# Prologue conditioning sums on two alternating accumulator pairs, and the first hidden-state chunk of the feed-forward sub-layer moved into the layer-norm loop

A Trainium2 kernel in raw Bass, reviewed for correctness before it was run.

## The reference

~~~python
import math
import jax, jax.numpy as jnp
from jax import lax
import numpy as np
D_MODEL = 2048
BATCH = 1
SEQ = 256
DEPTH = 2
D_MIX = D_MODEL
RET_HEADS = 4
RET_DIM = D_MIX // 4
RET_HEAD_DIM = RET_DIM // RET_HEADS
RET_CHUNK = 128
ROPE_BASE = 10000.0
HG_HEADS = 4
HG_DIM = D_MIX // 4
HG_HEAD_DIM = HG_DIM // HG_HEADS
HG_CHUNK = 64
M_DIM = D_MIX - RET_DIM - HG_DIM
M_HEAD_DIM = 64
M_HEADS = M_DIM // M_HEAD_DIM
M_GROUPS = 2
M_STATE = 128
M_CONV = 4
M_CHUNK = 128
M_CONV_DIM = M_DIM + 2 * M_GROUPS * M_STATE
D_FF = 4 * D_MODEL
DEEPNORM_ALPHA = (2 * DEPTH) ** 0.25
DEEPNORM_BETA = (8 * DEPTH) ** -0.25
LN_EPS = 1e-5
RMS_EPS = 1e-6
N_ADA = 6
IN_SPLITS = (RET_DIM, RET_DIM, RET_DIM, RET_DIM,
             HG_DIM, HG_DIM, HG_DIM, HG_DIM,
             M_DIM, M_CONV_DIM, M_HEADS)
IN_COLS = 4 * RET_DIM + 4 * HG_DIM + M_DIM + M_CONV_DIM + M_HEADS
kernel_name = "hymba_style_ret_hgrn2_ssd_deepnorm_adaln"
def layer_norm(x, g, b):
    xf = x.astype(jnp.float32)
    mu = jnp.mean(xf, axis=-1, keepdims=True)
    var = jnp.mean(jnp.square(xf - mu), axis=-1, keepdims=True)
    return ((xf - mu) * lax.rsqrt(var + LN_EPS) * g + b).astype(x.dtype)
def rms_norm(x):
    xf = x.astype(jnp.float32)
    return xf * lax.rsqrt(jnp.mean(jnp.square(xf), axis=-1, keepdims=True) + RMS_EPS)
def rotary(positions):
    inv_freq = 1.0 / (ROPE_BASE ** jnp.linspace(0.0, 1.0, RET_HEAD_DIM // 2, dtype=jnp.float32))
    ang = positions[..., None].astype(jnp.float32) * inv_freq
    return jnp.cos(ang)[:, :, None, :], jnp.sin(ang)[:, :, None, :]
def apply_rotary(t, cos, sin):
    half = t.shape[-1] // 2
    t1, t2 = t[..., :half], t[..., half:]
    return jnp.concatenate([t1 * cos - t2 * sin, t1 * sin + t2 * cos], axis=-1)
def chunked_scalar_decay(q, k, v, log_a, chunk):
    b, l, h, n = q.shape
    p = v.shape[-1]
    nc = l // chunk
    q = q.reshape(b, nc, chunk, h, n)
    k = k.reshape(b, nc, chunk, h, n)
    v = v.reshape(b, nc, chunk, h, p)
    cum = jnp.cumsum(log_a.astype(jnp.float32).reshape(b, nc, chunk, h), axis=2)
    mask = jnp.tril(jnp.ones((chunk, chunk), bool))[None, None, :, :, None]
    seg = cum[:, :, :, None, :] - cum[:, :, None, :, :]
    decay = jnp.exp(jnp.where(mask, seg, -jnp.inf))
    scores = jnp.einsum('bcihn,bcjhn->bcijh', q, k) * decay
    y_intra = jnp.einsum('bcijh,bcjhp->bcihp', scores, v)
    k_end = k * jnp.exp(cum[:, :, -1:, :] - cum)[..., None]
    states = jnp.einsum('bcjhn,bcjhp->bchnp', k_end, v)
    chunk_decay = jnp.exp(cum[:, :, -1, :])
    def step(s, inp):
        st, dc = inp
        return dc[..., None, None] * s + st, s
    s0 = jnp.zeros((b, h, n, p), jnp.float32)
    _, s_prev = lax.scan(step, s0, (jnp.moveaxis(states, 1, 0), jnp.moveaxis(chunk_decay, 1, 0)))
    s_prev = jnp.moveaxis(s_prev, 0, 1)
    y_inter = jnp.einsum('bcihn,bchnp->bcihp', q * jnp.exp(cum)[..., None], s_prev)
    return (y_intra + y_inter).reshape(b, l, h, p)
def chunked_vector_decay(q, k, v, log_f, chunk):
    b, l, h, dk = q.shape
    dv = v.shape[-1]
    nc = l // chunk
    def to_chunks(t):
        return jnp.moveaxis(t.reshape(b, nc, chunk, *t.shape[2:]), 1, 0)
    mask = jnp.tril(jnp.ones((chunk, chunk), bool))[None, :, :, None, None]
    def step(state, inp):
        qc, kc, vc, gc = inp
        cum = jnp.cumsum(gc, axis=1)
        rel = jnp.exp(jnp.where(mask, cum[:, :, None] - cum[:, None], -jnp.inf))
        scores = jnp.einsum('bihd,bjhd,bijhd->bijh', qc, kc, rel)
        y = (jnp.einsum('bijh,bjhv->bihv', scores, vc)
             + jnp.einsum('bihd,bhdv->bihv', qc * jnp.exp(cum), state))
        total = cum[:, -1]
        state = (jnp.exp(total)[..., None] * state
                 + jnp.einsum('bjhd,bjhv->bhdv', kc * jnp.exp(total[:, None] - cum), vc))
        return state, y
    s0 = jnp.zeros((b, h, dk, dv), jnp.float32)
    _, y = lax.scan(step, s0, (to_chunks(q), to_chunks(k), to_chunks(v),
                               to_chunks(log_f.astype(jnp.float32))))
    return jnp.moveaxis(y, 0, 1).reshape(b, l, h, dv)
def retention(q, k, v, g, positions):
    b, l, _ = q.shape
    q = q.reshape(b, l, RET_HEADS, RET_HEAD_DIM)
    k = k.reshape(b, l, RET_HEADS, RET_HEAD_DIM)
    v = v.reshape(b, l, RET_HEADS, RET_HEAD_DIM)
    cos, sin = rotary(positions)
    q = apply_rotary(q, cos, sin)
    k = apply_rotary(k, cos, sin) * (RET_HEAD_DIM ** -0.5)
    log_gamma = jnp.log(1.0 - jnp.exp2(-5.0 - jnp.arange(RET_HEADS, dtype=jnp.float32)))
    log_a = jnp.broadcast_to(log_gamma, (b, l, RET_HEADS))
    o = rms_norm(chunked_scalar_decay(q, k, v, log_a, RET_CHUNK))
    return jax.nn.silu(g.astype(jnp.float32)) * o.reshape(b, l, RET_DIM)
def hgrn2(q, f_raw, i, g, lb, norm_w):
    b, l, _ = q.shape
    f = lb + (1.0 - lb) * jax.nn.sigmoid(f_raw.astype(jnp.float32))
    log_f = jnp.log(f)
    k = 1.0 - f
    shp = (b, l, HG_HEADS, HG_HEAD_DIM)
    o = chunked_vector_decay(q.reshape(shp), k.reshape(shp), i.reshape(shp), log_f.reshape(shp), HG_CHUNK)
    o = rms_norm(o).reshape(b, l, HG_DIM) * norm_w
    return o * jax.nn.silu(g.astype(jnp.float32))
def causal_conv(u, w, bias):
    out = lax.conv_general_dilated(u, w.astype(u.dtype)[:, None, :], window_strides=(1,),
                                   padding=[(M_CONV - 1, 0)],
                                   dimension_numbers=('NWC', 'WIO', 'NWC'),
                                   feature_group_count=u.shape[-1])
    return out + bias
def mamba2(z, xbc, dt_raw, conv_w, conv_b, dt_bias, a_log, d_skip, norm_w):
    b, l, _ = z.shape
    xbc = jax.nn.silu(causal_conv(xbc, conv_w, conv_b))
    xs, bm, cm = jnp.split(xbc, [M_DIM, M_DIM + M_GROUPS * M_STATE], axis=-1)
    xs = xs.reshape(b, l, M_HEADS, M_HEAD_DIM)
    rep = M_HEADS // M_GROUPS
    bm = jnp.repeat(bm.reshape(b, l, M_GROUPS, M_STATE), rep, axis=2)
    cm = jnp.repeat(cm.reshape(b, l, M_GROUPS, M_STATE), rep, axis=2)
    dt = jax.nn.softplus(dt_raw.astype(jnp.float32) + dt_bias)
    a = -jnp.exp(a_log.astype(jnp.float32))
    y = chunked_scalar_decay(cm, bm, xs * dt[..., None], dt * a, M_CHUNK)
    y = y + xs * d_skip[:, None]
    y = y.reshape(b, l, M_DIM) * jax.nn.silu(z.astype(jnp.float32))
    y = rms_norm(y.reshape(b, l, M_GROUPS, M_DIM // M_GROUPS)).reshape(b, l, M_DIM)
    return y * norm_w
def hybrid_mixer(h, positions, lb, w_in, w_out, hg_norm_w, conv_w, conv_b, dt_bias, a_log, d_skip, m_norm_w):
    proj = h @ w_in
    idx = [int(s) for s in np.cumsum(IN_SPLITS)[:-1]]
    rq, rk, rv, rg, hq, hf, hi, hg, mz, mxbc, mdt = jnp.split(proj, idx, axis=-1)
    o_ret = retention(rq, rk, rv, rg, positions)
    o_hg = hgrn2(hq, hf, hi, hg, lb, hg_norm_w)
    o_m = mamba2(mz, mxbc, mdt, conv_w, conv_b, dt_bias, a_log, d_skip, m_norm_w)
    o = jnp.concatenate([o_ret, o_hg, o_m], axis=-1).astype(h.dtype)
    return o @ w_out
def setup_inputs(seed: int = 0) -> dict:
    key = jax.random.key(seed)
    ks = jax.random.split(key, 20)
    f32 = jnp.float32
    nrm = lambda k, shp, s: jax.random.normal(k, shp, f32) * s
    dt0 = jnp.exp(jax.random.uniform(ks[12], (DEPTH, M_HEADS), f32, math.log(1e-3), math.log(1e-1)))
    return {
        "x": nrm(ks[0], (BATCH, SEQ, D_MODEL), 1.0),
        "c": nrm(ks[1], (BATCH, D_MODEL), 1.0),
        "positions": jnp.tile(jnp.arange(SEQ, dtype=jnp.int32)[None], (BATCH, 1)),
        "lb_logits": nrm(ks[2], (DEPTH, HG_DIM), 0.1),
        "w_in": nrm(ks[3], (DEPTH, D_MODEL, IN_COLS), D_MODEL ** -0.5),
        "w_out": nrm(ks[4], (DEPTH, D_MIX, D_MODEL), D_MIX ** -0.5 * DEEPNORM_BETA),
        "w_ada": nrm(ks[5], (DEPTH, D_MODEL, N_ADA * D_MODEL), 0.3 * D_MODEL ** -0.5),
        "b_ada": nrm(ks[6], (DEPTH, N_ADA * D_MODEL), 0.02),
        "ln_g": 1.0 + nrm(ks[7], (DEPTH, 2, D_MODEL), 0.02),
        "ln_b": nrm(ks[8], (DEPTH, 2, D_MODEL), 0.02),
        "hg_norm_w": 1.0 + nrm(ks[9], (DEPTH, HG_DIM), 0.02),
        "m_conv_w": nrm(ks[10], (DEPTH, M_CONV, M_CONV_DIM), M_CONV ** -0.5),
        "m_conv_b": nrm(ks[11], (DEPTH, M_CONV_DIM), 0.02),
        "m_dt_bias": dt0 + jnp.log(-jnp.expm1(-dt0)),
        "m_a_log": jnp.log(jax.random.uniform(ks[13], (DEPTH, M_HEADS), f32, 1.0, 16.0)),
        "m_d": 1.0 + nrm(ks[14], (DEPTH, M_HEADS), 0.02),
        "m_norm_w": 1.0 + nrm(ks[15], (DEPTH, M_DIM), 0.02),
        "w1": nrm(ks[16], (DEPTH, D_MODEL, D_FF), D_MODEL ** -0.5),
        "w2": nrm(ks[17], (DEPTH, D_FF, D_MODEL), D_FF ** -0.5 * DEEPNORM_BETA),
    }
def reference(x, c, positions, lb_logits, w_in, w_out, w_ada, b_ada, ln_g, ln_b, hg_norm_w,
              m_conv_w, m_conv_b, m_dt_bias, m_a_log, m_d, m_norm_w, w1, w2):
    p = jax.nn.softmax(lb_logits.astype(jnp.float32), axis=0)
    lbs = jnp.cumsum(p, axis=0) - p[0]
    cond = jax.nn.silu(c)
    for l in range(DEPTH):
        ada = (cond @ w_ada[l] + b_ada[l])[:, None, :]
        sh_m, sc_m, g_m, sh_f, sc_f, g_f = jnp.split(ada, N_ADA, axis=-1)
        h = x * (1.0 + sc_m) + sh_m
        y = hybrid_mixer(h, positions, lbs[l], w_in[l], w_out[l], hg_norm_w[l], m_conv_w[l],
                         m_conv_b[l], m_dt_bias[l], m_a_log[l], m_d[l], m_norm_w[l])
        x = layer_norm(DEEPNORM_ALPHA * x + (1.0 + g_m) * y, ln_g[l, 0], ln_b[l, 0])
        h = x * (1.0 + sc_f) + sh_f
        y = jnp.square(jax.nn.relu(h @ w1[l])) @ w2[l]
        x = layer_norm(DEEPNORM_ALPHA * x + (1.0 + g_f) * y, ln_g[l, 1], ln_b[l, 1])
    return x
_drawn_inputs = setup_inputs
def setup_inputs(seed=0):
    import zlib
    import numpy as np
    out = dict(_drawn_inputs(seed))
    spreads = {}
    factors = {'lb_logits': 5.962, 'hg_norm_w': 8.0, 'm_conv_b': 5.687, 'm_d': 8.0, 'm_norm_w': 7.327}
    for name, (base, spread) in spreads.items():
        noise = np.random.default_rng([zlib.crc32(name.encode()), seed]).standard_normal(out[name].shape)
        drawn = base * np.exp(spread * noise) if base else spread * noise
        out[name] = __import__('jax').numpy.asarray(drawn.astype(out[name].dtype))
    for name, factor in factors.items():
        out[name] = (out[name] * factor).astype(out[name].dtype)
    return out
~~~

## The kernel before

This version passed the check below.

Parts that the change does not touch are left out, as marked.

~~~python
import math
from contextlib import ExitStack
import numpy as np
import concourse.bass as bass
from concourse import mybir
ALU = mybir.AluOpType
ACT = mybir.ActivationFunctionType
AX = mybir.AxisListType
F32 = mybir.dt.float32
F32R = mybir.dt.float32r
BF16 = mybir.dt.bfloat16
I32 = mybir.dt.int32
ds = bass.ds
P = 128
D = 2048
SEQ = 256
DEPTH = 2
KT = D // P
DFF = 4 * D
IN_COLS = 6672
UW = 1024
RAW_SLOTS, W_SLOTS = 8, 4
PRO_SLOTS = 16
AHEAD = 2
ADA_LAG = 4
NPASS = 25
NUNIT = NPASS * KT
FF0 = 9
POOL_END = FF0 * KT - RAW_SLOTS
BY_POOL = [n for n in range(7, POOL_END) if n % 4 == 3 or (n % 4 == 1 and 2 <= n // KT < 4)]
POOL_UNITS = len(BY_POOL)
GROUPS = 4
ALPHA = (2 * DEPTH) ** 0.25
LN_EPS, RMS_EPS = 1e-5, 1e-6
COL0 = [2048, 3072, 5120, 6144, 0, 1024, 4096]
OUT_ORDER = [4, 5, 6, 7, 0, 1, 2, 3] + list(range(8, 16))
TWO_PI = 2 * math.pi
# ... lines 38 to 40 left out
MAGIC = 1.5 * 2.0 ** 23
K_ID, K_ML, K_TRI, K_DG = 0, 128, 128 + 9 * 128, 128 + 9 * 128 + 384
K_KEEP = K_DG + 1024
K_LM, K_FREQ = K_KEEP, K_KEEP + 1024
K_ALL = K_FREQ + 64
T_C, T_HGW, T_CB, T_MNW, T_CW, T_LB = 192, 208, 216, 240, 256, 352
LINKS = {"act": 0, "dve": 65, "pool": 7}
# ... lines 48 to 71 left out
def hybrid_trunk(nc, x, c, positions, lb_logits, w_in, w_out, w_ada, b_ada, ln_g, ln_b, hg_norm_w,
                 m_conv_w, m_conv_b, m_dt_bias, m_a_log, m_d, m_norm_w, w1, w2, consts, out):
    with ExitStack() as ctx:
# ... lines 75 to 83 left out
        X = sb("X", [P, 2, D])
# ... lines 85 to 90 left out
        RAW = sb("RAW", [P, RAW_SLOTS, UW])
        WH = sb("WH", [P, W_SLOTS, UW], F32R)
        WL = sb("WL", [P, W_SLOTS, UW], F32R)
        ADR = sb("ADR", [P, 2, UW])
        ACC = sb("ACC", [P, UW])
        K = sb("K", [P, K_KEEP])
        LM = sb("LM", [P, 8 * P], BF16)
        COS = sb("COS", [P, 2, 64])
        SIN = sb("SIN", [P, 2, 64])
        PT = sb("PT", [P, 360])
        ADA = sb("ADA", [P, DEPTH * 96])
        CT = sb("CT", [P, KT])
        LBT = sb("LBT", [P, DEPTH * 4])
        OML = sb("OML", [P, DEPTH * 4])
        MD = sb("MD", [P, DEPTH * 16])
        DTB = sb("DTB", [16, DEPTH])
        NA = sb("NA", [16, DEPTH])
        SC = sb("SC", [P, 2, KT])
        SH = sb("SH", [P, 2, KT])
        GC = sb("GC", [P, KT])
        GCh = sb("GCh", [P, KT], F32R)
        GCl = sb("GCl", [P, KT], F32R)
        IDR = sb("IDR", [P, P], F32R)
# ... lines 114 to 122 left out
        BN = sb("BN", [P, 2, 4, 6])
        MV = sb("MV", [P, 2, 2])
        NMR = sb("NMR", [P, 2])
        RV = sb("RV", [P, 8])
        RR = sb("RR", [P, 8])
        RA = sb("RA", [P, 8])
        SSQ = sb("SSQ", [P, 8])
        DTR = sb("DTR", [P, 2, 16])
        DTC = sb("DTC", [P, 2, 2, 16])
        CROSSK = sb("CROSSK", [P, P])
        AL1 = sb("AL1", [P, 1])
        IDLE = sb("IDLE", [P, 4])
        ACT_IDLE = sb("ACT_IDLE", [P, 1])
        SM = sb("SM", [P, P])
        SX = sb("SX", [P, P])
        w_at = place["at"]
        KB = 1024
        def W(name, kb, shape, dt=F32):
            return sb(name, shape, dt, at=w_at + kb * KB)
        XS = W("XS", 0, [P, 2, 1024])
        QT = W("QT", 8, [P, 4, SEQ])
        KTt = W("KTt", 12, [P, 4, SEQ])
        LF = W("LF", 16, [P, 2, 512])
        V = W("V", 20, [P, 2, 512])
        SG = W("SG", 24, [P, 2, 512])
        MS = W("MS", 28, [P, 8, P])
# ... lines 149 to 152 left out
        E, EQ = E2[:, 0], EQ2[:, 0]
        U = sb("U", [P, 8, SEQ], at=t2h_at + 8 * KB)
        CV = sb("CV", [P, 8, SEQ], at=t2l_at + 8 * KB)
        XD = sb("XD", [P, 2, 1024], at=t2h_at + 8 * KB)
        BU = W("BU", 4, [P, 4, SEQ])
        BC = W("BC", 8, [P, 4, SEQ])
        CB2 = W("CB2", 12, [P, 4, SEQ])
        SB = W("SB", 12, [P, 2, 384])
        DTW = [sb(f"DTW{i}", [16, SEQ], at=w_at + (28 + i) * KB) for i in range(4)]
        CUM = sb("CUM", [16, SEQ], at=t2l_at + 14 * KB)
        DTT = sb("DTT", [16, SEQ], at=t2l_at + 15 * KB)
        MW = sb("MW", [P, 2, 2, 384], at=t2l_at + 8 * KB)
        QK = W("QK", 20, [P, 2, 1024])
# ... lines 166 to 168 left out
        RSG = W("RSG", 12, [P, 2, 512])
        RQT = sb("RQT", [P, 4, SEQ], at=t2h_at + 8 * KB)
        RKT = sb("RKT", [P, 4, SEQ], at=t2h_at + 12 * KB)
        SR = sb("SR", [P, 4, 384], at=t2l_at + 8 * KB)
        RO = W("RO", 28, [P, 2, 512])
        ZS = W("ZS", 20, [P, 2, 1024])
        JUNK = W("JUNK", 16, [P, 8, P])
        TX = W("TX", 0, [P, 4, SEQ])
        TM = {1: W("TM1", 20, [P, 4, SEQ]), 2: W("TM2", 8, [P, 4, SEQ])}
        TM[3] = TM[2]
        HJ = W("HJ", 0, [P, P])
        GB = W("GB", 8, [P, D])
        LNG = W("LNG", 16, [P, D])
        LNB = W("LNB", 24, [P, D])
        R = W("R", 0, [P, 2, 512])
        SQ = W("SQ", 4, [P, 2, 512])
        Y4 = W("Y4", 0, [P, 4, 512])
        ACC2 = W("ACC2", 24, [P, UW])
        RAW2 = sb("RAW2", [P, PRO_SLOTS - RAW_SLOTS, UW], at=t2h_at)
        ST = W("ST", 0, [P, 3, P])
        LMs = W("LMs", 8, [P, 1024])
        FREQ = W("FREQ", 12, [P, 64])
        POSI = sb("POSI", [P, 2], I32, at=w_at + 13 * KB)
        POSF = W("POSF", 14, [P, 2])
        ANG = W("ANG", 16, [P, 2, 64])
        RND = W("RND", 17, [P, 2, 64])
        S2 = W("S2", 18, [P, 2, 64])
        E16 = W("E16", 19, [P, KT])
        LX = W("LX", 20, [P, 8])
        LMX = W("LMX", 21, [P, 4])
        AL = W("AL", 22, [16, DEPTH])
        PB = [ctx.enter_context(nc.psum_tensor(f"PB{i}", [P, 512], F32)) for i in range(8)]
        class Signal:
            def __init__(self, name, per=0, first=0):
                self.sem = ctx.enter_context(nc.semaphore(name))
# ... lines 204 to 213 left out
        ada_in = [Signal(f"ada_in{i}", 16 * 96) for i in range(2)]
        ada_mac = Signal("ada_mac", 192, 64 + 2)
        ada_sum = Signal("ada_sum", 12, 4)
        ada_cols = Signal("ada_cols", 12, 4)
        x_last = Signal("x_last", 4)
# ... lines 219 to 325 left out
        HG_O = [(2, 8), (2, 11), (2, 14), (3, 4), (3, 8), (3, 11), (3, 14), (4, 4)]
        CONV = [(3, 4), (3, 5), (3, 7), (3, 8), (3, 10), (3, 11), (3, 13), (3, 14)]
        HG_EARLY = (1, 5)
        M_CUM, M_ARG = [3, 4, 5, 6, 7, 8, 10, 11], [4, 5, 6, 7, 8, 9, 11, 12]
        M_MUL, M_Y = [5, 6, 7, 8, 9, 10, 12, 13], [6, 7, 8, 9, 11, 12, 13, 14]
# ... lines 331 to 362 left out
        def _(sp):
            def ada_load(count, unit, row, col):
                sp.wait_ge(ada_mac.sem, count(unit + 1))
                sp.dma_start(ADR[:, unit % 2, :], w_ada_r[ds(row, P), ds(col, UW)]
                             ).then_inc(ada_in[unit % 2].sem, 16)
# ... lines 368 to 374 left out
            for a in range(64):
                if a >= PRO_SLOTS:
                    sp.wait_ge(ada_mac.sem, a - PRO_SLOTS + 3)
                dst, arrived = pro_slot(a)
                sp.dma_start(dst, w_ada_r[(a % 16) * P:(a % 16 + 1) * P, (a // 16) * UW:(a // 16 + 1) * UW]
# ... lines 380 to 409 left out
            for ch in range(4):
                sp.wait_ge(x_ready.sem, x_ready.at(DEPTH - 1, 4 + ch + 1))
                cols = slice(ch * 512, (ch + 1) * 512)
                sp.dma_start(out_r[:, :, cols], X[:, :, cols]).then_inc(out_done.sem, 16)
            sp.wait_ge(out_done.sem, 16 * 4)
        @block.gpsimd
        def _(pool):
# ... lines 417 to 420 left out
            pool.memset(IDLE[:, :], 0.0)
            pool.memset(SSQ[:, :], 1.0).then_inc(ada_mac.sem, 2)
            pool.dma_start(X[:, :, :], x_r).then_inc(pro_x.sem, 16)
            pool.wait_ge(pro_x.sem, 16)
# ... lines 425 to 554 left out
        def _(act):
# ... lines 556 to 575 left out
            act.wait_ge(pro_T.sem, 1)
            act.activation(PT[:, :], PB[0][:, 0:360], ACT.Copy).then_inc(pro_pt.sem, 1)
            act.wait_ge(pro_pt.sem, 1)
            act.activation(E16[:, :], PT[:, T_C:T_C + KT], ACT.Exp, scale=-1.0).then_inc(pro_act.sem, 1)
            act.wait_ge(pro_in.sem, 16 * 7)
            act.activation(AL[:, :], AL[:, :], ACT.Exp).then_inc(pro_act.sem, 1)
            act.wait_ge(pro_dve.sem, 1)
            act.activation(LX[:, :], LX[:, :], ACT.Exp).then_inc(pro_act.sem, 1)
            act.wait_ge(pro_dve.sem, 2)
            act.activation(SIN[:, :, :], ANG[:, :, :], ACT.Sin).then_inc(pro_act.sem, 1)
            act.activation(S2[:, :, :], ANG[:, :, :], ACT.Sin, scale=0.5).then_inc(pro_act.sem, 1)
            def hi_split(layer, n, m, loads_before, w=UW):
                act.wait_ge(raw_in[m % RAW_SLOTS].sem, raw_in[0].at(layer, (loads_before + 1) * 16))
                act.wait_ge(unit_done.sem, unit_done.at(layer, n + 1) - W_SLOTS)
                act.activation(WH[:, m % W_SLOTS, 0:w], RAW[:, m % RAW_SLOTS, 0:w], ACT.Copy
                               ).then_inc(hi_done.sem, 1)
            def t_out(tt_, src, k, dst, hi_sig, scale, bias):
                for j in range(2):
                    s = scale[:, j:j + 1] if scale is not None else 1.0
                    b = bias[:, j:j + 1] if bias is not None else 0.0
                    cols = src[:, j * SEQ:(j + 1) * SEQ]
                    act.activation(tt_[:, (k + j) % 4, :], cols, ACT.Identity, bias=b, scale=s)
                    act.activation(dst[:, j, :], cols, ACT.Identity, bias=b, scale=s).then_inc(hi_sig.sem, 1)
            def h_chunk(layer, s, ch):
                if ch == 0:
                    act.wait_ge(cols_set.sem, cols_set.at(layer, s + 1))
                for b in (2 * ch, 2 * ch + 1):
# ... lines 603 to 605 left out
                    act.wait_ge(xT.sem, xT.at(layer, 8 * s + b + 1))
                    t_out(TX, work(s * FF0, b % 4), kt, HTh[:, kt:kt + 2, :], hT_hi, SC[:, s, kt:kt + 2],
                          SH[:, s, kt:kt + 2])
            def t2_chunk(layer, which, p, banks, kt0, count0, weights=None):
                act.wait_ge(t2_T.sem, t2_T.at(layer, which))
                for i, b in enumerate(banks):
                    kt, k = kt0 + 2 * i, count0 + 2 * i
                    if k >= 6:
                        act.wait_ge(t2_ready.sem, t2_ready.at(layer, k - 2))
                    t_out(TM[which], work(p, b), k, T2h[:, kt:kt + 2, :], t2_hi,
                          None if weights is None else weights[:, 2 * i:2 * i + 2], None)
            def rsqrt(layer, k, cols):
                act.wait_ge(rs_in.sem, rs_in.at(layer, k))
                act.activation(RA[:, 0:cols], RV[:, 0:cols], ACT.Sqrt).then_inc(rs_act.sem, 1)
            def layer_norm_rows(layer, s):
                rsqrt(layer, 4 + s, 2)
                act.wait_ge(rs_out.sem, rs_out.at(layer, 4 + s))
                for ch in range(1, 4):
                    for r in range(2):
                        xc = X[:, r, ch * 512:(ch + 1) * 512]
                        ins = act.activation(xc, xc, ACT.Identity, bias=NMR[:, r:r + 1], scale=RR[:, r:r + 1])
                    ins.then_inc(ln_norm.sem, 1)
            def gate_rows(layer, k, p, parts):
                act.wait_ge(g_bc.sem, g_bc.at(layer, k))
                for i, b in enumerate(parts):
                    ins = act.activation(GB[:, b * 512:(b + 1) * 512], work(p, i)[:, :], ACT.Copy)
                ins.then_inc(g_ready.sem, 1)
            def evacuate(layer, p):
                act.wait_ge(unit_done.sem, unit_done.at(layer, KT * (p + 1)))
                halves = [(r, h) for r in range(2) for h in range(2)]
                if p == 0:
                    act.activation(QT[:, 0:2, :], bank(0, 0)[:, :], ACT.Copy)
                    act.activation(QT[:, 2:4, :], bank(0, 1)[:, :], ACT.Copy)
                    act.activation(EQ[:, 0:4, :], bank(0, 2)[:, :], ACT.Sigmoid)
                    ins = act.activation(EQ[:, 4:8, :], bank(0, 3)[:, :], ACT.Sigmoid)
# ... lines 641 to 677 left out
            with act.Fori(0, DEPTH) as layer:
                link.start(layer)
                h_chunk(layer, 0, 0)
                for p in range(FF0):
                    for kt in range(KT):
# ... lines 683 to 781 left out
                            for b in range(4):
                                ins = act.activation(ZS[:, b // 2, (b % 2) * 512:(b % 2 + 1) * 512], XS[:, b // 2, (b % 2) * 512:(b % 2 + 1) * 512],
                                                     ACT.Square, accum_out=SSQ[:, b:b + 1])
                            ins.then_inc(m_sq.sem, 1)
                            rsqrt(layer, 3, 4)
                        if at == (7, 9):
                            t2_chunk(layer, 3, 7, (0, 1, 2, 3), 8, 8, cMNW)
                        if at == (7, 13):
                            act.wait_ge(t2_ready.sem, t2_ready.at(layer, 16))
                            gate_rows(layer, 1, 7, range(4))
                for n in range(FF0 * KT + AHEAD, FF0 * KT + W_SLOTS):
                    hi_split(layer, n, n, n // RAW_SLOTS)
                layer_norm_rows(layer, 0)
                h_chunk(layer, 1, 0)
                with act.Fori(0, GROUPS) as g:
                    def relu_evac(s):
                        act.wait_ge(unit_done.sem, unit_done.at(layer, KT * (FF0 + g * 4 + s + 1)))
                        k0 = g * 8 + 4 * s
                        if s == 0:
                            act.wait_ge(x_add.sem, x_add.at(layer, 8 + g * 8))
                        for b in range(5):
                            if b < 4:
                                if b >= 2 or s == 1:
                                    act.wait_ge(ff_sq.sem, ff_sq.at(layer, k0 + b - 1))
                                act.activation(R[:, b % 2, :], bank(FF0 + s, b)[:, :], ACT.Relu
                                               ).then_inc(ff_relu.sem, 1)
                            if b >= 1:
# ... lines 809 to 812 left out
                    def split(m):
                        hi_split(layer, g * 64 + FF0 * KT + m, m, g * 8 + FF0 * KT // RAW_SLOTS + m // RAW_SLOTS)
                    for m in range(4 * KT):
                        s, kt = divmod(m, KT)
                        if W_SLOTS <= m + AHEAD < 4 * KT:
                            split(m + AHEAD)
                        if s == 0 and kt in (3, 7, 11):
                            with act.If(g < 1):
                                h_chunk(layer, 1, (kt + 1) // 4)
                        if kt == 1 and s in (1, 2):
                            relu_evac(s - 1)
                        if m == 36:
                            with act.If(g < 1):
                                gate_rows(layer, 2, FF0 + s, (0, 1))
                    with act.If(g + GROUPS * layer < GROUPS * DEPTH - 1):
                        for m in range(4 * KT, 4 * KT + W_SLOTS):
# ... lines 829 to 834 left out
        def _(dve):
            link = Order(dve, order["dve"])
            tt, ts, stt = dve.tensor_tensor, dve.tensor_scalar, dve.scalar_tensor_tensor
            def ada_mul(in_sem, in_count, mac_count, sums, w, k):
                dve.wait_ge(in_sem, in_count)
                if k == 0:
                    if sums is not None:
                        dve.wait_ge(ada_sum.sem, sums)
                    ins = ts(ACC[:, :], w, CT[:, 0:1], None, ALU.mult)
                else:
                    dve.wait_ge(ada_mac.sem, mac_count)
                    ins = stt(ACC[:, :], w, CT[:, k:k + 1], ACC[:, :], ALU.mult, ALU.add)
                ins.then_inc(ada_mac.sem, 1)
            def ada_out(sum_count, col, bank_ap):
                dve.wait_ge(ada_sum.sem, sum_count)
                tt(ADA[:, ds(col, 8)], bank_ap[:, 0:8], PT[:, ds(col, 8)], ALU.add).then_inc(ada_cols.sem, 1)
            def tables():
                dve.wait_ge(pro_in.sem, 16 * 7)
# ... lines 853 to 859 left out
                lb0, lb1 = PT[:, T_LB:T_LB + 4], PT[:, T_LB + 4:T_LB + 8]
                link(tt(LMX[:, :], lb0, lb1, ALU.max))
                tt(LX[:, 0:4], lb0, LMX[:, :], ALU.subtract)
                tt(LX[:, 4:8], lb1, LMX[:, :], ALU.subtract).then_inc(pro_dve.sem, 1)
                link(ts(RND[:, :, :], ANG[:, :, :], 1.0 / TWO_PI, MAGIC, ALU.mult, ALU.add))
                link(ts(RND[:, :, :], RND[:, :, :], MAGIC, None, ALU.subtract))
                for part in (C1, C2, C3):
                    link(stt(ANG[:, :, :], RND[:, :, :], -part, ANG[:, :, :], ALU.mult, ALU.add))
                ts(ANG[:, :, :], ANG[:, :, :], 3.1415925, -3.1415925, ALU.min, ALU.max).then_inc(pro_dve.sem, 1)
            def tables_end():
                dve.wait_ge(pro_act.sem, 5)
                ts(NA[:, :], AL[:, :], -1.0, None, ALU.mult)
                link(tt(LMX[:, :], LX[:, 0:4], LX[:, 4:8], ALU.add))
                link(dve.reciprocal(LMX[:, :], LMX[:, :]))
                dve.memset(LBT[:, 0:4], 0.0)
                link(tt(LBT[:, 4:8], LX[:, 4:8], LMX[:, :], ALU.mult))
                ts(OML[:, :], LBT[:, :], -1.0, 1.0, ALU.mult, ALU.add)
                link(tt(S2[:, :, :], S2[:, :, :], S2[:, :, :], ALU.mult))
                link(ts(COS[:, :, :], S2[:, :, :], -2.0, 1.0, ALU.mult, ALU.add))
            dve.wait_ge(pro_act.sem, 1)
            link(ts(E16[:, :], E16[:, :], 1.0, None, ALU.add))
            link(dve.reciprocal(E16[:, :], E16[:, :]))
            link(tt(CT[:, :], E16[:, :], PT[:, T_C:T_C + KT], ALU.mult))
            for a in range(64):
                if a == 32:
                    tables()
                if a == 40:
                    tables_end()
                block_, arrived = pro_slot(a)
                acc, k = (ACC2 if a % 2 else ACC), a % 16
                dve.wait_ge(arrived, 16 * (a // PRO_SLOTS + 1))
                if k < 2:
                    if a >= 16:
                        dve.wait_ge(ada_sum.sem, a // 16)
                    ins = ts(acc[:, :], block_, CT[:, k:k + 1], None, ALU.mult)
                else:
                    dve.wait_ge(ada_mac.sem, a + 1)
                    ins = stt(acc[:, :], block_, CT[:, k:k + 1], acc[:, :], ALU.mult, ALU.add)
                ins.then_inc(ada_mac.sem, 1)
                if 64 - PRO_SLOTS <= a < 64 - RAW_SLOTS:
                    dve.wait_ge(ada_mac.sem, a + 3)
                    dve.memset(IDLE[:, 3:4], 0.0).then_inc(lo_done.sem, 1)
                if a % 16 == 15 and a < 63:
                    ada_out(a // 16 + 1, (a // 16) * 8, PB[4])
            def lo_split(layer, n, m, w=UW):
                dve.wait_ge(hi_done.sem, hi_done.at(layer, n + 1))
                tt(WL[:, m % W_SLOTS, 0:w], RAW[:, m % RAW_SLOTS, 0:w], WH[:, m % W_SLOTS, 0:w].bitcast(F32),
                   ALU.subtract).then_inc(lo_done.sem, 1)
            def t_lo(tt_, hi_sig, hi_count, k, hi, lo, ready):
                dve.wait_ge(hi_sig.sem, hi_count)
                tt(lo, tt_[:, k % 4, :], hi.bitcast(F32), ALU.subtract).then_inc(ready.sem, 1)
            def h_chunk(layer, s, ch):
                for kt in range(4 * ch, 4 * ch + 4):
                    t_lo(TX, hT_hi, hT_hi.at(layer, 16 * s + kt + 1), kt, HTh[:, kt, :], HTl[:, kt, :], hT_ready)
            def t2_chunk(layer, which, kt0, count0, n):
                for i in range(n):
                    t_lo(TM[which], t2_hi, t2_hi.at(layer, count0 + i + 1), count0 + i, T2h[:, kt0 + i, :],
                         T2l[:, kt0 + i, :], t2_ready)
            def newton(layer, k, cols):
                dve.wait_ge(rs_act.sem, rs_act.at(layer, k))
                link(dve.reciprocal(RR[:, 0:cols], RA[:, 0:cols]))
                link(tt(RA[:, 0:cols], RR[:, 0:cols], RR[:, 0:cols], ALU.mult))
                link(tt(RA[:, 0:cols], RA[:, 0:cols], RV[:, 0:cols], ALU.mult))
                link(ts(RA[:, 0:cols], RA[:, 0:cols], -0.5, 1.5, ALU.mult, ALU.add))
                return tt(RR[:, 0:cols], RR[:, 0:cols], RA[:, 0:cols], ALU.mult)
            def rms(layer, k, cols, width_):
                ts(RV[:, 0:cols], SSQ[:, 0:cols], 1.0 / width_, RMS_EPS, ALU.mult, ALU.add).then_inc(rs_in.sem, 1)
                newton(layer, k, cols).then_inc(rs_out.sem, 1)
            def row_stats(layer, chunks, adds, last=None):
                dve.wait_ge(x_add.sem, adds)
                for r in range(2):
                    if last is not None and r:
                        dve.wait_ge(x_last.sem, x_last.at(layer, last))
                    for ch in chunks:
                        ins = dve.bn_stats(BN[:, r, ch, :], X[:, r, ch * 512:(ch + 1) * 512])
                return ins
            def layer_norm_rows(layer, s, stats, units=()):
                link(stats)
                dve.memset(IDLE[:, 2:3], 0.0)
                dve.bn_aggr(MV[:, 0, :], BN[:, 0, :, :].rearrange("p a b -> p (a b)"))
                link(dve.bn_aggr(MV[:, 1, :], BN[:, 1, :, :].rearrange("p a b -> p (a b)")))
                ts(RV[:, 0:2], MV[:, :, 1], LN_EPS, None, ALU.add).then_inc(rs_in.sem, 1)
                dve.wait_ge(ln_gb_in.sem, ln_gb_in.at(layer, 32 * (s + 1)))
                for r in range(2):
                    xc = X[:, r, 0:512]
                    ins = stt(xc, xc, MV[:, r, 0:1], LNG[:, 0:512], ALU.subtract, ALU.mult)
                link(ins)
                link(newton(layer, 4 + s, 2))
                stt(NMR[:, :], MV[:, :, 0], -1.0, RR[:, 0:2], ALU.mult, ALU.mult).then_inc(rs_out.sem, 1)
                for r in range(2):
                    xc = X[:, r, 0:512]
                    ins = stt(xc, xc, RR[:, r:r + 1], LNB[:, 0:512], ALU.mult, ALU.add)
                ins.then_inc(x_ready.sem, 1)
                for u in units:
                    lo_split(layer, u, u)
                for ch in range(1, 4):
                    dve.wait_ge(ln_norm.sem, ln_norm.at(layer, 3 * s + ch))
                    xc = X[:, :, ch * 512:(ch + 1) * 512]
                    tt(xc, xc, bc(LNG[:, ch * 512:(ch + 1) * 512].unsqueeze(1), [P, 2, 512]), ALU.mult
                       ).then_inc(ln_mul.sem, 1)
            def gate_y(layer, p, k, half, passes, ready):
                dve.wait_ge(unit_done.sem, passes)
                dve.wait_ge(g_ready.sem, g_ready.at(layer, ready))
                for b in range(4):
                    if not (isinstance(k, int) and k + b < 2):
                        dve.wait_ge(x_add.sem, x_add.at(layer, k + b - 1))
                    col = half * UW + (b % 2) * 512
                    tt(R[:, b % 2, :], bank(p, b)[:, :], GB[:, col:col + 512], ALU.mult).then_inc(gated.sem, 1)
            def last_gate_y(layer, p, k, passes, ready):
                dve.wait_ge(unit_done.sem, passes)
                dve.wait_ge(g_ready.sem, g_ready.at(layer, ready))
                dve.wait_ge(x_add.sem, x_add.at(layer, k))
                for r in (1, 0):
                    for c in range(2):
                        col = UW + c * 512
                        tt(Y4[:, 2 * r + c, :], bank(p, 2 * r + c)[:, :], GB[:, col:col + 512], ALU.mult
                           ).then_inc(gated.sem, 1)
                for c in range(2):
                    xc = X[:, 0, UW + c * 512:UW + c * 512 + 512]
                    dve.wait_ge(gated.sem, gated.at(layer, k + c + 3))
                    tt(xc, xc, Y4[:, c, :], ALU.add).then_inc(x_add.sem, 2)
            def sub_layer_cols(layer, s):
                a0 = layer * 96 + 48 * s
                ts(SC[:, s, :], ADA[:, ds(a0 + 16, 16)], 1.0, None, ALU.add)
                dve.tensor_copy(SH[:, s, :], ADA[:, ds(a0, 16)]).then_inc(cols_set.sem, 1)
            def gate_cols(layer, k, a0, c0, n):
                g, hi = GC[:, c0:c0 + n], GCh[:, c0:c0 + n]
                link(ts(g, ADA[:, ds(layer * 96 + a0 + c0, n)], 1.0, None, ALU.add))
                link(dve.tensor_copy(hi, g))
                tt(GCl[:, c0:c0 + n], g, hi.bitcast(F32), ALU.subtract).then_inc(g_cols.sem, 1)
            def conv(layer, src, dst, j, t, last):
                dve.wait_ge(cv_in.sem, cv_in.at(layer, t + 1))
# ... lines 992 to 1013 left out
            with dve.Fori(0, DEPTH) as layer:
# ... lines 1015 to 1027 left out
                for p in range(FF0):
                    for kt in range(KT):
# ... lines 1030 to 1108 left out
                        if at == (6, 6):
                            for h in range(4):
                                dve.wait_ge(r_s.sem, r_s.at(layer, h // 2 + 1))
                                dg = K_DG + h * SEQ
                                tt(SR[:, h, 0:SEQ], work(6, h)[:, 0:SEQ], K[:, dg:dg + SEQ], ALU.mult)
                                tt(SR[:, h, SEQ:384], work(6, h)[:, SEQ:384], K[:, dg:dg + P], ALU.mult
                                   ).then_inc(r_sm.sem, 1)
                        if at == (6, 9):
# ... lines 1117 to 1120 left out
                        if at == (7, 2):
                            dve.wait_ge(set_free.sem, set_free.at(layer, 7))
                            dve.wait_ge(m_ye.sem, m_ye.at(layer, 2))
                            for r in range(2):
                                ins = tt(XS[:, r, :], XS[:, r, :], ZS[:, r, :], ALU.mult)
                            ins.then_inc(m_z.sem, 1)
                        if at == (7, 3):
# ... lines 1128 to 1135 left out
                            t2_chunk(layer, 3, 8, 8, 8)
                        if at == (7, 11):
                            dve.wait_ge(ada_cols.sem, ada_cols.at(layer, 2))
                            gate_cols(layer, 1, 32, 0, 16)
                        if at == (8, 1):
                            gate_y(layer, 7, 0, 0, unit_done.at(layer, KT * (8)), 1)
                        if at == (8, 8):
                            row_stats(layer, (0, 1), x_add.at(layer, 4))
                dve.wait_ge(ada_cols.sem, ada_cols.at(layer, 6))
                sub_layer_cols(layer, 1)
                last_gate_y(layer, 8, 4, unit_done.at(layer, KT * FF0), 1)
                layer_norm_rows(layer, 0, row_stats(layer, (2, 3), x_add.at(layer, 8), 2),
                                [FF0 * KT + AHEAD, FF0 * KT + AHEAD + 1])
                h_chunk(layer, 1, 0)
                with dve.Fori(0, GROUPS) as g:
                    def group(ada):
                        for m in range(4 * KT):
                            s, kt = divmod(m, KT)
                            if W_SLOTS <= m + AHEAD < 4 * KT:
                                lo_split(layer, g * 64 + FF0 * KT + m + AHEAD, m + AHEAD)
                            if s == 0 and kt in (3, 7, 11):
                                with dve.If(g < 1):
                                    h_chunk(layer, 1, (kt + 1) // 4)
                            if ada and m >= 2 and ada_due(m - 2, 32, 2) is not None:
                                half = ada_due(m - 2, 32, 2)
                                ada_out(ada_sum.at(layer, g * 2 + 7 + half),
                                        ((layer * 12 + g * 2 + 10 + half) % 24) * 8, work(FF0 + s, 3))
                            for a in ada_units(m, 32, 2) if ada else ():
                                ada_mul(ada_in[a % 2].sem, ada_in[0].at(layer, g * 256 + 16 * (48 + a // 2 + 1)),
                                        ada_mac.at(layer, g * 32 + 96 + a), ada_sum.at(layer, g * 2 + 6 + a // 16),
                                        ADR[:, a % 2, :], a % 16)
                            if s in (1, 2) and kt == 1:
                                for b in range(4):
                                    k = g * 8 + 4 * (s - 1) + b
                                    dve.wait_ge(ff_hi.sem, ff_hi.at(layer, k + 1))
                                    t = 8 * (s - 1) + 2 * b
                                    tt(T2l[:, t:t + 2, :], SQ[:, b % 2, :].rearrange("p (a b) -> p a b", a=2),
                                       T2h[:, t:t + 2, :].bitcast(F32), ALU.subtract).then_inc(ff_ready.sem, 1)
                            if m == 1:
                                with dve.If(g > 0):
                                    gate_y(layer, FF0 + 3, g * 8 + 4, 1, unit_done.at(layer, KT * (g * 4 + FF0)), 3)
                            if ada and m in (34, 63):
                                with dve.If(g < 1):
# ... lines 1179 to 1181 left out
                            if m == 49:
                                gate_y(layer, FF0 + 2, g * 8 + 8, 0, unit_done.at(layer, KT * (g * 4 + FF0 + 3)), 2)
                            if m == 58:
                                with dve.If(g > GROUPS - 2):
# ... lines 1186 to 1188 left out
                    with dve.Else():
                        group(False)
                    with dve.If(g + GROUPS * layer < GROUPS * DEPTH - 1):
                        for m in range(4 * KT, 4 * KT + W_SLOTS):
                            lo_split(layer, g * 64 + FF0 * KT + m, m)
                last_gate_y(layer, FF0 + 3, 36, unit_done.at(layer, KT * NPASS), 3)
                layer_norm_rows(layer, 1, row_stats(layer, (2, 3), x_add.at(layer, 40), 4))
                link.end("dve")
        @block.tensor
        def _(pe):
            mm, tr = pe.matmul, pe.transpose
            def ada_sums(mac_count, bank_ap):
                pe.wait_ge(ada_mac.sem, mac_count)
                for i in range(8):
                    ins = mm(bank_ap[:, i:i + 1], ACC[:, i * P:(i + 1) * P], ones, start=True, stop=True)
                ins.then_inc(ada_sum.sem, 1)
            pe.wait_ge(pro_st.sem, 16 * 9)
            for j, rows in enumerate((P, P, 104)):
                ins = tr(PB[0][:, j * P:j * P + rows], ST[0:rows, j, :], ident[0:rows, 0:rows])
            ins.then_inc(pro_T.sem, 1)
            for q in range(4):
                if q:
                    pe.wait_ge(ada_cols.sem, q)
                else:
                    pe.wait_ge(pro_in.sem, 16 * 7)
                pe.wait_ge(ada_mac.sem, 16 * (q + 1) + 2)
                for i in range(8):
                    cols = slice(i * P, (i + 1) * P)
                    mm(PB[4][:, i:i + 1], ACC[:, cols], ones, start=True, stop=False)
                    ins = mm(PB[4][:, i:i + 1], ACC2[:, cols], ones, start=False, stop=True)
                ins.then_inc(ada_sum.sem, 1)
            pe.wait_ge(ada_cols.sem, 4)
            def x_transpose(layer, s, ch):
                pe.wait_ge(x_ready.sem, x_ready.at(layer, 4 * s + ch + 1) - 4)
                if ch >= 2:
                    pe.wait_ge(hT_hi.sem, hT_hi.at(layer, 16 * s + 4 * (ch - 1)))
                for b in (2 * ch, 2 * ch + 1):
                    for j in range(2):
                        for r in range(2):
                            kt = 2 * b + j
                            ins = tr(work(s * FF0, b % 4)[:, j * SEQ + r * P:j * SEQ + (r + 1) * P],
                                     X[:, r, kt * P:(kt + 1) * P], ident)
                    ins.then_inc(xT.sem, 1)
            def unit(layer, n, m, p, kt, left, kind, first, last):
# ... lines 1233 to 1235 left out
                if kind == "rows":
                    for r in range(2):
                        rows = slice(r * P, (r + 1) * P)
                        for i, (a, w) in enumerate(((lh, WH), (lh, WL), (ll, WH))):
                            for h in range(2):
                                ins = mm(bank(p, 2 * r + h)[:, :], a[:, kt, rows], w[:, k, h * 512:(h + 1) * 512],
                                         start=first and i == 0, stop=last and i == 2)
                else:
                    tiles = 4 if kind == "bc" else 8
                    for j in range(tiles):
                        dst = bank(p, j // 2)[:, (j % 2) * SEQ:(j % 2 + 1) * SEQ]
                        cols = slice(j * P, (j + 1) * P)
                        for i, (a, w) in enumerate(((lh, WH), (ll, WH), (lh, WL))):
                            ins = mm(dst, w[:, k, cols], a[:, kt, :], start=first and i == 0 and j % 2 == 0,
                                     stop=last and i == 2, skip_group_check=True)
                    if kind == "bc":
# ... lines 1252 to 1256 left out
            def hg_levels(layer, i, p):
# ... lines 1258 to 1265 left out
                mm(work(p, 1)[:, 0:384], f, K[:, K_ML + 512:K_ML + 896], start=True, stop=True)
                mm(work(p, 1)[:, 384:512], f, K[:, last:last + P], start=True, stop=True).then_inc(hg_x.sem, 1)
            def hg_scores(layer, i, p):
                h, t = divmod(i, 2)
# ... lines 1270 to 1519 left out
_INS = ["x", "c", "positions", "lb_logits", "w_in", "w_out", "w_ada", "b_ada", "ln_g", "ln_b", "hg_norm_w",
        "m_conv_w", "m_conv_b", "m_dt_bias", "m_a_log", "m_d", "m_norm_w", "w1", "w2"]
def kernel(**inputs):
# ... lines 1523 to 1527 left out
    for name in _INS + ["consts"]:
        a = constants() if name == "consts" else np.ascontiguousarray(inputs[name])
        arrays[f"in_{name}"] = a
        args.append(nc.dram_tensor(f"in_{name}", a.shape, mybir.dt.from_np(a.dtype), kind="ExternalInput").ap())
    args.append(nc.dram_tensor("out_0", (1, SEQ, D), F32, kind="ExternalOutput").ap())
# ... lines 1533 to 1536 left out
~~~

## The change

The prologue multiplies 64 blocks of `w_ada` into accumulators and sums them over partitions on TensorE. Two pairs of accumulators now alternate, so VectorE can begin the next quarter while TensorE still sums the last one. Each result is collected eight blocks into the following quarter, and the final pair is added on VectorE so that the last sum takes half as many matmuls. In the first layer norm, ScalarE and VectorE now build the first four transposed hidden tiles after chunk 1, so TensorE can start the feed-forward pass before chunks 2 and 3 are finished.

~~~diff
--- before.py
+++ after.py
@@ -182,9 +182,9 @@
         LNB = W("LNB", 24, [P, D])
         R = W("R", 0, [P, 2, 512])
         SQ = W("SQ", 4, [P, 2, 512])
         Y4 = W("Y4", 0, [P, 4, 512])
-        ACC2 = W("ACC2", 24, [P, UW])
+        PACC = [[ACC, W("ACC2", 24, [P, UW])], [W("ACC3", 28, [P, UW]), W("ACC4", 4, [P, UW])]]
         RAW2 = sb("RAW2", [P, PRO_SLOTS - RAW_SLOTS, UW], at=t2h_at)
         ST = W("ST", 0, [P, 3, P])
         LMs = W("LMs", 8, [P, 1024])
         FREQ = W("FREQ", 12, [P, 64])
@@ -616,16 +616,18 @@
                           None if weights is None else weights[:, 2 * i:2 * i + 2], None)
             def rsqrt(layer, k, cols):
                 act.wait_ge(rs_in.sem, rs_in.at(layer, k))
                 act.activation(RA[:, 0:cols], RV[:, 0:cols], ACT.Sqrt).then_inc(rs_act.sem, 1)
-            def layer_norm_rows(layer, s):
+            def layer_norm_rows(layer, s, then=None):
                 rsqrt(layer, 4 + s, 2)
                 act.wait_ge(rs_out.sem, rs_out.at(layer, 4 + s))
                 for ch in range(1, 4):
                     for r in range(2):
                         xc = X[:, r, ch * 512:(ch + 1) * 512]
                         ins = act.activation(xc, xc, ACT.Identity, bias=NMR[:, r:r + 1], scale=RR[:, r:r + 1])
                     ins.then_inc(ln_norm.sem, 1)
+                    if ch == 1 and then:
+                        then()
             def gate_rows(layer, k, p, parts):
                 act.wait_ge(g_bc.sem, g_bc.at(layer, k))
                 for i, b in enumerate(parts):
                     ins = act.activation(GB[:, b * 512:(b + 1) * 512], work(p, i)[:, :], ACT.Copy)
@@ -790,10 +792,9 @@
                             act.wait_ge(t2_ready.sem, t2_ready.at(layer, 16))
                             gate_rows(layer, 1, 7, range(4))
                 for n in range(FF0 * KT + AHEAD, FF0 * KT + W_SLOTS):
                     hi_split(layer, n, n, n // RAW_SLOTS)
-                layer_norm_rows(layer, 0)
-                h_chunk(layer, 1, 0)
+                layer_norm_rows(layer, 0, lambda: h_chunk(layer, 1, 0))
                 with act.Fori(0, GROUPS) as g:
                     def relu_evac(s):
                         act.wait_ge(unit_done.sem, unit_done.at(layer, KT * (FF0 + g * 4 + s + 1)))
                         k0 = g * 8 + 4 * s
@@ -885,23 +886,25 @@
                     tables()
                 if a == 40:
                     tables_end()
                 block_, arrived = pro_slot(a)
-                acc, k = (ACC2 if a % 2 else ACC), a % 16
+                acc, k = PACC[a // 16 % 2][a % 2], a % 16
                 dve.wait_ge(arrived, 16 * (a // PRO_SLOTS + 1))
                 if k < 2:
-                    if a >= 16:
-                        dve.wait_ge(ada_sum.sem, a // 16)
+                    if a >= 32:
+                        dve.wait_ge(ada_sum.sem, a // 16 - 1)
                     ins = ts(acc[:, :], block_, CT[:, k:k + 1], None, ALU.mult)
                 else:
                     dve.wait_ge(ada_mac.sem, a + 1)
                     ins = stt(acc[:, :], block_, CT[:, k:k + 1], acc[:, :], ALU.mult, ALU.add)
                 ins.then_inc(ada_mac.sem, 1)
                 if 64 - PRO_SLOTS <= a < 64 - RAW_SLOTS:
                     dve.wait_ge(ada_mac.sem, a + 3)
                     dve.memset(IDLE[:, 3:4], 0.0).then_inc(lo_done.sem, 1)
-                if a % 16 == 15 and a < 63:
-                    ada_out(a // 16 + 1, (a // 16) * 8, PB[4])
+                if a >= 16 and a % 16 == 8:
+                    ada_out(a // 16, (a // 16 - 1) * 8, PB[4])
+            dve.wait_ge(ada_mac.sem, 64 + 2)
+            tt(PACC[1][0][:, :], PACC[1][0][:, :], PACC[1][1][:, :], ALU.add).then_inc(pro_dve.sem, 1)
             def lo_split(layer, n, m, w=UW):
                 dve.wait_ge(hi_done.sem, hi_done.at(layer, n + 1))
                 tt(WL[:, m % W_SLOTS, 0:w], RAW[:, m % RAW_SLOTS, 0:w], WH[:, m % W_SLOTS, 0:w].bitcast(F32),
                    ALU.subtract).then_inc(lo_done.sem, 1)
@@ -932,9 +935,9 @@
                         dve.wait_ge(x_last.sem, x_last.at(layer, last))
                     for ch in chunks:
                         ins = dve.bn_stats(BN[:, r, ch, :], X[:, r, ch * 512:(ch + 1) * 512])
                 return ins
-            def layer_norm_rows(layer, s, stats, units=()):
+            def layer_norm_rows(layer, s, stats, units=(), then=None):
                 link(stats)
                 dve.memset(IDLE[:, 2:3], 0.0)
                 dve.bn_aggr(MV[:, 0, :], BN[:, 0, :, :].rearrange("p a b -> p (a b)"))
                 link(dve.bn_aggr(MV[:, 1, :], BN[:, 1, :, :].rearrange("p a b -> p (a b)")))
@@ -949,15 +952,17 @@
                 for r in range(2):
                     xc = X[:, r, 0:512]
                     ins = stt(xc, xc, RR[:, r:r + 1], LNB[:, 0:512], ALU.mult, ALU.add)
                 ins.then_inc(x_ready.sem, 1)
-                for u in units:
-                    lo_split(layer, u, u)
                 for ch in range(1, 4):
                     dve.wait_ge(ln_norm.sem, ln_norm.at(layer, 3 * s + ch))
                     xc = X[:, :, ch * 512:(ch + 1) * 512]
                     tt(xc, xc, bc(LNG[:, ch * 512:(ch + 1) * 512].unsqueeze(1), [P, 2, 512]), ALU.mult
                        ).then_inc(ln_mul.sem, 1)
+                    if ch == 1 and then:
+                        lo_split(layer, units[0], units[0])
+                        then()
+                        lo_split(layer, units[1], units[1])
             def gate_y(layer, p, k, half, passes, ready):
                 dve.wait_ge(unit_done.sem, passes)
                 dve.wait_ge(g_ready.sem, g_ready.at(layer, ready))
                 for b in range(4):
@@ -1144,10 +1149,9 @@
                 dve.wait_ge(ada_cols.sem, ada_cols.at(layer, 6))
                 sub_layer_cols(layer, 1)
                 last_gate_y(layer, 8, 4, unit_done.at(layer, KT * FF0), 1)
                 layer_norm_rows(layer, 0, row_stats(layer, (2, 3), x_add.at(layer, 8), 2),
-                                [FF0 * KT + AHEAD, FF0 * KT + AHEAD + 1])
-                h_chunk(layer, 1, 0)
+                                [FF0 * KT + AHEAD, FF0 * KT + AHEAD + 1], lambda: h_chunk(layer, 1, 0))
                 with dve.Fori(0, GROUPS) as g:
                     def group(ada):
                         for m in range(4 * KT):
                             s, kt = divmod(m, KT)
@@ -1211,12 +1215,16 @@
                     pe.wait_ge(ada_cols.sem, q)
                 else:
                     pe.wait_ge(pro_in.sem, 16 * 7)
                 pe.wait_ge(ada_mac.sem, 16 * (q + 1) + 2)
+                if q == 3:
+                    pe.wait_ge(pro_dve.sem, 3)
                 for i in range(8):
                     cols = slice(i * P, (i + 1) * P)
-                    mm(PB[4][:, i:i + 1], ACC[:, cols], ones, start=True, stop=False)
-                    ins = mm(PB[4][:, i:i + 1], ACC2[:, cols], ones, start=False, stop=True)
+                    even, odd = PACC[q % 2]
+                    ins = mm(PB[4][:, i:i + 1], even[:, cols], ones, start=True, stop=q == 3)
+                    if q < 3:
+                        ins = mm(PB[4][:, i:i + 1], odd[:, cols], ones, start=False, stop=True)
                 ins.then_inc(ada_sum.sem, 1)
             pe.wait_ge(ada_cols.sem, 4)
             def x_transpose(layer, s, ch):
                 pe.wait_ge(x_ready.sem, x_ready.at(layer, 4 * s + ch + 1) - 4)
~~~

## The check

The check is the build for the chip, then a run in the instruction-level simulator with its race detector on. The run must end, and the outputs must be finite and agree with the reference within bounds. The ways it can end:

A. it passes
B. a data race: two accesses to the same memory (SBUF, PSUM or DRAM) that nothing orders, a PSUM bank conflict among them
C. a semaphore race: a wait that different increments can meet, or an increment or clear that is not ordered with a wait and can change what the wait sees
D. deadlock or hang: instructions wait on each other for ever, whether the build finds the cycle, the simulator stops, or the run times out
E. NaN or inf turns up in an output or on the way
F. wrong values: finite, but they differ from the reference by more than the check allows
G. a read of memory that was never written or still holds another tile's data, or an access out of bounds
H. the build refuses the kernel: no space, an operand or instruction that the hardware rules do not allow, or a check of the builder such as low-precision accumulation
I. the chip stops the program with an error

## The review, before the run

**New buffers.** `ACC3` covers 28–32 KB of the work area and `ACC4` 4–8 KB. The prologue tenants shown are `ST` 0–1.5, `LMs` 8–12, small tables from 12 up to 22, and `ACC2` 24–28. Nothing overlaps, and `LNB` already reaches 32 KB, so space is unchanged. Later tenants (`XS`, `BU`, `MS`, `DTW`) hold results of the weight passes. TensorE runs those after `pe.wait_ge(pro_dve.sem, 3)` and `pe.wait_ge(ada_cols.sem, 4)`, so they follow the last use. `TX` stops at 4 KB.

**Accumulator reuse.**
- Blocks 16 and 17 write fresh memory and need no wait.
- Blocks 32 and 33 overwrite what sum q=0 read and wait for `ada_sum` 1.
- Blocks 48 and 49 overwrite what q=1 read and wait for 2.
- The formula `a // 16 - 1` gives exactly these values.
- For k ≥ 2, `ada_mac >= a + 1` means two pool counts plus blocks 0 to a−2, which is the previous write of the same accumulator. Each `ts` fills its whole buffer first.

**`PB[4]` and the counts.** `ada_out` runs at a = 24, 40 and 56, with sums 1, 2, 3 and columns 0, 8, 16. TensorE waits for `ada_cols` q before overwriting the bank. At a = 24 VectorE needs q=0, which needs `ada_mac` 18, already reached after block 15. At 40 it needs 34 and at 56 it needs 50, both reached. There is no cycle. The fourth collection is in omitted code; it stays after the loop, and TensorE still waits for four.

**Final add.** VectorE waits for `ada_mac` 66, which is 2 + 64, so both chains have landed. The add then raises `pro_dve` from 2 to 3; `tables()` gives the other two in the shown code. TensorE waits for 3 before reading `PACC[1][0]`. At q=3 each column is one start-and-stop matmul, and `ins` is bound to it. For q < 3 the pair for one column stays adjacent, so the bank-wide clearing of written bits that the Trainium skill's PSUM page describes cannot lose a partial sum. Only fp32 summation order changes.

**Layer norm: place of least trust.** VectorE now waits inside the loop for ScalarE's `hT_hi`, while chunks 2 and 3 are outstanding. The chain is:
1. VectorE raises `x_ready` for chunk 0 before the loop.
2. TensorE's `x_transpose(layer, 1, 0)` needs only that count.
3. ScalarE raises `ln_norm` for chunk 1 before calling `then()`, then waits for `cols_set` (set before `last_gate_y`) and `xT`.
4. VectorE raises `ln_mul` for chunk 1, then waits for `hT_hi`.

No link needs chunk 2 or 3. A transpose of chunk 1 queued next waits for chunk 1's `x_ready`, which needs the `ln_mul` already raised and nothing of chunks 2 or 3. The risk is an omitted TensorE wait for all four chunks before that transpose; `x_transpose` itself shows none.

**Weight splits.** Units 146 and 147 keep their order, so `lo_done` counts the same units. Their high halves are made before ScalarE enters the norm. `POOL_END` is 136, so no GpSimd split interleaves. Units 144 and 145 were split during pass 8, and unit 146 is needed only after tile 2 is ready. The raw loads behind these splits are not needed by the chunk.

**Reuse around the moved chunk.**
- `TX` covers `Y4[:, 0:2]`, which VectorE read before raising `x_ready`.
- The PSUM banks behind the transposes were read by `last_gate_y`, also before `x_ready`.
- `RR` and `NMR` are not rewritten before ScalarE's chunks 2 and 3.
- `HTh` readers in earlier passes finished before `x_ready`.

**Other checks.** No `link` call is added or removed, so `LINKS` still holds. The s = 1 call passes no `then` and previously had no units, so it is unchanged.

Chances: A 0.88, B 0.04, C 0.01, D 0.04, E 0.005, F 0.01, G 0.005, H 0.01, I 0.
Forecast: A

## The result

The version passed the check.

## Why

The version passed, so the orderings below were enough in the simulator. The runs do not show which of them were necessary, and no run with a part left out is shown.

**Two accumulator pairs.** TensorE reads pair `PACC[q % 2]`, and VectorE returns to that pair two quarters later.
- Blocks 32 and 33 wait for `ada_sum` 1, and blocks 48 and 49 for 2, through `dve.wait_ge(ada_sum.sem, a // 16 - 1)`.
- The same counts are already met in VectorE's own order. `ada_out(a // 16, (a // 16 - 1) * 8, PB[4])` waits for sum 1 at a = 24 and sum 2 at a = 40. The wait at the start of a quarter therefore states an ordering that exists, and becomes the only guard if the collection moves past that wait.

**Collection half a quarter late.** VectorE at a = 24 needs sum 1. That sum needs `ada_mac` 18, reached after block 15.
- The old first argument `a // 16 + 1` at the new place would have deadlocked (not run). VectorE would stand at a = 24, ahead of blocks 25 to 31 in its own queue. It would wait for sum 2, which needs `ada_mac` 34 and so block 31.
- `PB[4]` is still one bank, and `pe.wait_ge(ada_cols.sem, q)` keeps TensorE from overwriting it before VectorE has read it.

**The added last pair.** `dve.wait_ge(ada_mac.sem, 64 + 2)` covers the pool's 2 and all 64 blocks, so both inputs of the in-place add have landed. The Trainium skill's page on VectorE perf modes says program order alone does not make a same-engine read after write safe.
- The add raises `pro_dve` to 3, and TensorE waits for that at q = 3. `ada_mac` 66 alone would let TensorE read the accumulator while VectorE writes it. `pro_dve` 2 was already reached in `tables()`. Either slip leaves the read unordered (not run).
- `stop=q == 3` closes each column, since no second matmul follows.

**Memory.** `ACC3` takes 28–32 KB and `ACC4` 4–8 KB. No printed prologue tenant lies there. TensorE passes `pe.wait_ge(ada_cols.sem, 4)` before the weight-pass matmuls that feed later tenants such as `Y4`, which covers 0–8 KB.

**The moved chunk.** On ScalarE, `then()` follows chunk 1's `ln_norm` increment. On VectorE it follows chunk 1's `ln_mul` increment. The chunk needs `x_ready` for chunk 0, raised before the loop, and `cols_set`, raised before `last_gate_y`.
- Placing `h_chunk(layer, 1, 2)` there would have hung (not run). ScalarE's wait for the transposes would stand before its own normalisation of chunk 2, and those transposes need chunk 2 finished.
- `lo_split` keeps the order 146, 147, so `lo_done` still counts the same units. Both high halves are issued before ScalarE's `layer_norm_rows`.

**Not settled.** The fourth collection, TensorE's call order around the second sub-layer and the definition of `work` are in lines left out. The pass covers them, but the text cannot prove them. Whether the change saves time is not shown.

## On a chip

Not run on a chip as far as shown. The adjacent start/stop pairs in `PB[4]` agree with the bank-wide clearing of written bits that the Trainium skill's PSUM page describes, and the orderings traced above rest on semaphores and queue order in the printed code, apart from the lines left out. Real timing of the overlapped chunk, and whether the stalls it aims at go away, are left open.

## The review in hindsight

The forecast was right. The deciding steps were two checks: the collection at a = 24, 40 and 56 against `ada_mac` 18, 34 and 50, which rules out a cycle, and the four-step chain through `x_ready`, `ln_norm`, `ln_mul` and `hT_hi`, which shows, as far as the printed code goes, that the moved chunk needs nothing from chunks 2 or 3.

One step was right but left out a second guard. Under accumulator reuse the review credits the wait `a // 16 - 1` alone. The `ada_out` calls at a = 24 and 40 already make VectorE wait for the same sums before blocks 32 and 48, so the reuse is ordered twice. This does not change the verdict, but it shows which wait carries the weight if either line is edited.

The review rightly marked as open TensorE's calls in omitted code. The pass answers that doubt; the printed lines do not.

## What to carry to other kernels

When buffers are doubled so that a result can be collected later, recount three things together: the reuse wait, the collection wait and the guard on the buffer that stayed single, here one PSUM bank. When work is moved into the middle of a producer loop, list every signal it waits for and check that none of them, followed back through every engine, depends on work queued behind that point on the waiting engine. An in-place combine needs both inputs covered by a wait or an explicit drain, and its reader needs an order behind the combine (here a new count), because the old count is reached before the combine starts.
